# A change to a kernel

A Trainium2 kernel in raw Bass. Each change is traced through the code before it is run; then its result is given, and at the end why.

## The inputs

From the reference program:

~~~python
D_MODEL = 1024
BATCH = 1
SEQ = 256
DEPTH = 2
CHUNK = 64
QBLK = 128
N_ATTN_HEADS = 8
ATTN_HEAD_DIM = 64
N_IDX_HEADS = 8
IDX_HEAD_DIM = 64
TOPK_MAX = 256
N_GLA_HEADS = 4
GLA_HEAD_K = 64
GLA_HEAD_V = 128
GLA_GATE_RANK = 16
GLA_GATE_TAU = 16.0
D_FF = 2816
PLE_DIM = 256
EPS = 1e-6
ATTN_W = N_ATTN_HEADS * ATTN_HEAD_DIM
IDX_Q_W = N_IDX_HEADS * IDX_HEAD_DIM
GLA_K_W = N_GLA_HEADS * GLA_HEAD_K
GLA_V_W = N_GLA_HEADS * GLA_HEAD_V
SPLIT_SIZES = (ATTN_W, ATTN_W, ATTN_W, IDX_Q_W, IDX_HEAD_DIM, N_IDX_HEADS,
               GLA_K_W, GLA_K_W, GLA_V_W, GLA_V_W, GLA_GATE_RANK, D_MODEL, D_MODEL)
W_IN = 5720
kernel_name = "hybrid_dsa_gla_macaron_ple"
_drawn_inputs = setup_inputs
def setup_inputs(seed: int = 0) -> dict:
    key = jax.random.key(seed)
    ks = jax.random.split(key, 24)
    nrm = lambda k, shape, fan: jax.random.normal(k, shape, jnp.float32) * (fan ** -0.5)
    gain = lambda k, shape: 1.0 + 0.01 * jax.random.normal(k, shape, jnp.float32)
    L = DEPTH
    return {
        "x": jax.random.normal(ks[0], (BATCH, SEQ, D_MODEL), jnp.float32),
        "p": jax.random.normal(ks[1], (DEPTH, BATCH, SEQ, PLE_DIM), jnp.float32),
        "w_in": nrm(ks[2], (L, D_MODEL, W_IN), D_MODEL),
        "gla_gate_w2": nrm(ks[3], (L, GLA_GATE_RANK, GLA_K_W), GLA_GATE_RANK),
        "gla_gate_b": 0.1 * jax.random.normal(ks[4], (L, GLA_K_W), jnp.float32),
        "gla_norm": gain(ks[5], (L, GLA_HEAD_V)),
        "w_branch_a": nrm(ks[6], (L, ATTN_W, D_MODEL), ATTN_W),
        "w_branch_b": nrm(ks[7], (L, GLA_V_W, D_MODEL), GLA_V_W),
        "w_out": nrm(ks[8], (L, D_MODEL, D_MODEL), D_MODEL),
        "norm_ff1": gain(ks[9], (L, D_MODEL)),
        "norm_mix": gain(ks[10], (L, D_MODEL)),
        "norm_ff2": gain(ks[11], (L, D_MODEL)),
        "norm_ple": gain(ks[12], (L, D_MODEL)),
        "ff1_w_gate": nrm(ks[13], (L, D_MODEL, D_FF), D_MODEL),
        "ff1_w_up": nrm(ks[14], (L, D_MODEL, D_FF), D_MODEL),
        "ff1_w_down": nrm(ks[15], (L, D_FF, D_MODEL), D_FF),
        "ff2_w_gate": nrm(ks[16], (L, D_MODEL, D_FF), D_MODEL),
        "ff2_w_up": nrm(ks[17], (L, D_MODEL, D_FF), D_MODEL),
        "ff2_w_down": nrm(ks[18], (L, D_FF, D_MODEL), D_FF),
        "ple_w_proj": nrm(ks[19], (L, PLE_DIM, D_MODEL), PLE_DIM),
        "ple_w_gate": nrm(ks[20], (L, D_MODEL, D_MODEL), D_MODEL),
        "norm_final": gain(ks[21], (D_MODEL,)),
    }
def setup_inputs(seed=0):
    import zlib
    import numpy as np
    out = dict(_drawn_inputs(seed))
    spreads = {}
    factors = {'gla_gate_b': 3.043,
     'gla_norm': 8.0,
     'norm_ff1': 4.909,
     'norm_mix': 3.511,
     'norm_ff2': 8.0,
     'norm_ple': 8.0,
     'norm_final': 5.49}
    for name, (base, spread) in spreads.items():
        noise = np.random.default_rng([zlib.crc32(name.encode()), seed]).standard_normal(out[name].shape)
        drawn = base * np.exp(spread * noise) if base else spread * noise
        out[name] = __import__('jax').numpy.asarray(drawn.astype(out[name].dtype))
    for name, factor in factors.items():
        out[name] = (out[name] * factor).astype(out[name].dtype)
    return out
~~~

## The kernel

This version passes the check below. Parts that the changes do not touch are left out, as marked.

~~~python
from contextlib import ExitStack
import numpy as np
import concourse.bass as bass
from concourse import mybir
F32 = mybir.dt.float32
F32R = mybir.dt.float32r
ACT = mybir.ActivationFunctionType
ALU = mybir.AluOpType
AX_X = mybir.AxisListType.X
P = 128
EPS = 1e-6
N_FF = 11
# ... lines 13 to 17 left out
PROJ = FF2 + 3 * N_FF
PGATE = PROJ + 1
CHUNKS = PGATE + 4
# ... lines 21 to 23 left out
LAST_TILES = (5, 7)
UP_BANKS = (6, 7, 0, 1, 2, 3)
SLOTS = 3
T = 256
D = 1024
LO_PLACE = 128
MOVING_PLACE = 192
BEFORE_HB = 96
TURNS = CHUNKS // SLOTS
HEAD_WORDS = 16
# ... lines 34 to 40 stand in the diff
IW_ROW, GA_ROWS = 80, (slice(64, 80), slice(96, 112))
JOBS = ["av0", "av1", "small", "iq0", "iq1", "wi"] + [f"sc{j}" for j in range(8)] + [
    "gq", "gk", "glog0", "glog1", "aq0", "aq1", "ak0", "ak1", "gv0", "gv1", "kdT", "lg0", "lg1", "gr0", "gr1", "U0", "U1"]
for _j in range(7):
    JOBS += [f"mg{_j}", f"pT{_j}", f"lv{_j}0", f"lv{_j}1"]
# ... lines 46 to 50 left out
BANK_OF = {j: i % MIX_BANKS for i, j in enumerate(j for j in JOBS[:JOBS.index("mg0")] if j != "glog1")}
# ... lines 52 to 55 left out
INDEX_OF = {j: sum(1 for i in JOBS[:n] if BANK_OF[i] == BANK_OF[j]) for n, j in enumerate(JOBS)}
# ... lines 57 to 61 left out
FILL_OF = {j: sum(1 for i in FILLED_JOBS[:n + 1] if BANK_OF[i] == BANK_OF[j]) for n, j in enumerate(FILLED_JOBS)}
STEPS = [(qt, r, m) for qt in range(2) for m in range(2) for r in range(2)]
# ... lines 64 to 66 left out
VECTOR_STEPS, SCALAR_STEPS, POOL_STEPS = 65, 8, 14
def hybrid_trunk(nc, a, out):
    L_N = a["gla_gate_w2"].shape[0]
    with ExitStack() as ctx:
        def sb(name, shape, dt=F32):
            line = 16
            held = ctx.enter_context(nc.sbuf_tensor(name, [*shape[:-1], -(-shape[-1] // line) * line], dt))
            return held[(slice(None),) * (len(shape) - 1) + (slice(0, shape[-1]),)]
        def sem(name):
            return ctx.enter_context(nc.semaphore(name))
        psum = ctx.enter_context(nc.psum_tensor("psum", [P, 8, 512], F32))
        bank = [psum[:, b, :] for b in range(8)]
# ... lines 79 to 82 left out
        raw = sb("raw", [P, SLOTS, 2048])
        w_hi = sb("w_hi", [P, SLOTS, 2048], F32R)
        sb("before_w_lo", [P, LO_PLACE // 4])
        w_lo = sb("w_lo", [P, SLOTS, 2048], F32R)
# ... lines 87 to 94 left out
        rb = sb("rb", [P, T])
# ... lines 96 to 98 left out
        diag = total.rearrange("p (a t) -> p a t", a=2)
        ones_r = sb("ones_r", [P, P], F32R)
        ones = ones_r.bitcast(F32)
# ... lines 102 to 104 left out
        gate_sum, gate_act, up_sum, gated_up = (gates[:, 2 * i:2 * i + 2, :] for i in range(4))
# ... lines 106 to 160 left out
        final = gates[:, 8:16, :]
        last_squared = relu[:, 1, :].rearrange("p (c t) -> p c t", t=T)
# ... lines 163 to 167 left out
        def both(t):
            return t.unsqueeze(1).to_broadcast([P, 2, t.shape[-1]])
        def high(pair):
            return psum[:, pair:pair + 2, 0:T]
        landed = [sem(f"landed{s}") for s in range(SLOTS)]
        hi_ready = [sem(f"hi_ready{s}") for s in range(SLOTS)]
        lo_ready = [sem(f"lo_ready{s}") for s in range(SLOTS)]
        chunk_done = [sem(f"chunk_done{s}") for s in range(SLOTS)]
        half_landed = sem("half_landed")
        piece_hi = sem("piece_hi")
        piece_lo = sem("piece_lo")
# ... lines 179 to 189 left out
        h_hi_ready = sem("h_hi_ready")
# ... lines 191 to 198 left out
        rb_sum = sem("rb_sum")
# ... lines 200 to 208 left out
        p_lo = sem("p_lo")
        pgate_scaled = sem("pgate_scaled")
        pgate_tanh = sem("pgate_tanh")
        tile_ready = sem("tile_ready")
        tile_scaled = sem("tile_scaled")
# ... lines 214 to 219 stand in the diff
        filled = [sem(f"filled{b}") for b in range(MIX_BANKS)]
        drained = [sem(f"drained{b}") for b in range(MIX_BANKS)]
        vector_step = sem("vector_step")
        scalar_step = sem("scalar_step")
        pool_step = sem("pool_step")
# ... lines 225 to 246 left out
        stored = sem("stored")
        pe_ticks, dve_ticks, pool_ticks, sp_ticks = (sem(f"{e}_ticks") for e in ("pe", "dve", "pool", "sp"))
# ... lines 249 to 254 left out
        def turn(L, n, g=0):
# ... lines 256 to 264 left out
        def piece(i):
            return slice(512 * i, 512 * i + 512)
        block = ctx.enter_context(nc.Block())
        @block.sync
        def _(sp):
            def chunk(L, n):
                s, t = turn(L, n)
                if L or n >= SLOTS:
                    sp.wait_ge(lo_ready[s], t - 1 + START)
                    wait_stands_alone(sp, sp_ticks)
                at = L * CHUNKS + n
                sp.dma_start(raw[:, s, :], a["weights"][at]).then_inc(landed[s], 16)
            def layer(L, last):
                for n in range(SLOTS, CHUNKS if last else CHUNKS + SLOTS):
                    if n == SMALL + 6:
                        wait_drained(sp, L, "small")
                        wait_stands_alone(sp, sp_ticks)
                        sp.dma_start(ikT[64:128, 0, :], ikT[0:64, 1, :]).then_inc(keys_copied, 16)
                    chunk(L, n)
                    if n == SMALL_LOADS:
                        sp.wait_ge(h_ready, of_norm(L, 0, 4))
                        wait_stands_alone(sp, sp_ticks)
                        sp.dma_start(gains[:, 1:5, :], a["gains"][L, :, 1:5, :]).then_inc(layer_landed, 16)
                        for c in range(2):
                            sp.dma_start(w2[GA_ROWS[c], c * P:(c + 1) * P], a["gla_gate_w2"][L, :, c * P:(c + 1) * P]).then_inc(layer_landed, 16)
                        sp.dma_start(gbias[:, :], a["gla_gate_b"][L].rearrange("(c p) -> p c", p=P),
                                     allow_slow_non_contiguous=True).then_inc(layer_landed, 16)
                        sp.dma_start(gnorm[:, :], a["gla_norm"][L].rearrange("(o n) -> o n", o=1).to_broadcast([P, P])
                                     ).then_inc(layer_landed, 16)
                        if L == 0:
                            sp.dma_start(consts[:, P:], a["consts"][:, P:]).then_inc(masks_landed, 16)
                    if n == FF2 + 8:
                        sp.wait_ge(hidden_lo, L * 22 + 12)
                        wait_stands_alone(sp, sp_ticks)
                        sp.dma_start(p_in, a["p"][L]).then_inc(p_landed, 16)
            for i in range(2):
                part = slice(*X_HALVES[i])
                sp.dma_start(x_all[:, part], a["x"][:, part]).then_inc(x_landed[i], 16)
                half = slice(1024 * i, 1024 * i + 1024)
                sp.dma_start(raw[:, 0, half], a["weights"][0, :, half]).then_inc(landed[0] if i else half_landed, 16)
            chunk(0, 1)
            chunk(0, 2)
            sp.dma_start(ident, a["consts"][:, 0:P]).then_inc(const_landed, 16)
# ... lines 308 to 317 stand in the diff
                s, t = turn(L, n, g)
                pe.wait_ge(lo_ready[s], t + START)
                return s
            def three(o, lh, ll, rh, rl, start, stop):
                pe.matmul(o, lh, rh, start=start, stop=False)
                pe.matmul(o, ll, rh, start=False, stop=False)
                return pe.matmul(o, lh, rl, start=False, stop=stop)
            def by_columns(s, o, h, columns=(0, 1)):
                wh, wl = (w[:, s, :].rearrange("p (k n) -> p k n", n=256) for w in (w_hi, w_lo))
# ... lines 327 to 331 left out
            def pairs(s, first, h, c, ks):
                wh, wl = (w[:, s, :].rearrange("p (k n) -> p k n", n=256) for w in (w_hi, w_lo))
# ... lines 334 to 340 left out
            def by_tokens(s, o, h, ks, first, last, ahead=None):
                wh, wl = (w[:, s, :].rearrange("p (k n) -> p k n", n=512) for w in (w_hi, w_lo))
                for i, k in enumerate(ks):
                    if ahead is not None:
                        ahead(k)
                    for t in range(2):
                        mm = three(o(t), h[0][:, k, t * P:(t + 1) * P], h[1][:, k, t * P:(t + 1) * P],
                                   wh[:, i, :], wl[:, i, :], first and i == 0, last and i == len(ks) - 1)
                return mm.then_inc(chunk_done[s], 1)
            def token_sums(L, k, b):
                pe.wait_ge(sq_added, of_norm(L, k, 4) + START)
                for t in range(2):
                    mm = pe.matmul(bank[b][:, T + t:T + t + 1], total[:, t * P:(t + 1) * P], ones[:, 0:1], start=True, stop=True)
                mm.then_inc(sums_done, 1)
            def spread(L, k, b):
                pe.wait_ge(diag_done, L * 4 + k + 1)
                if L == L_N:
                    pe.matmul(bank[b][:, 0:T], ones[:, :], diag[:, :, :].rearrange("p a t -> p (a t)"), start=True, stop=True
                              ).then_inc(rb_sum, 1)
                    return
                pe.matmul(bank[b][:, 0:T], ones_r[:, :], diag_hi[:, :, :].rearrange("p a t -> p (a t)"), start=True, stop=False)
                pe.matmul(bank[b][:, 0:T], ones_r[:, :], diag_lo[:, :, :].rearrange("p a t -> p (a t)"), start=False, stop=True
                          ).then_inc(rb_sum, 1)
            def ffn(L, off, f, h):
                F = L * 22 + f * 11
                k = 2 * f
                first = L == 0 and f == 0
                s = operands(L, off) if f else turn(L, off)[0]
                for m in range(4):
                    if f == 0 and m < 3:
                        pe.wait_ge(piece_lo, L * 3 + m + 1)
# ... lines 372 to 404 left out
                for c in range(N_FF):
                    s = operands(L, off + DOWN + c)
                    wh, wl = (w[:, s, :].rearrange("p (u n) -> p u n", n=256) for w in (w_hi, w_lo))
# ... lines 408 to 422 left out
            def mix(L):
# ... lines 424 to 430 left out
                def scores(qT_, kT_, name, j):
# ... lines 432 to 435 left out
                    for i in range(2):
                        for r in range(2):
                            rows = slice(64 * r, 64 * r + 64)
# ... lines 439 to 621 left out
                def branch(n, c, xh, xl, i, half):
                    s = operands(L, n + i) if half == 0 else turn(L, n + i)[0]
                    wh, wl = (w[:, s, :].rearrange("p (k n) -> p k n", n=512) for w in (w_hi, w_lo))
                    name = f"{c}{2 * i + half}"
                    wait_free(pe, L, name)
                    for cc in range(2):
                        cs = slice((2 * half + cc) * P, (2 * half + cc + 1) * P)
# ... lines 629 to 631 left out
                    if half == 0:
# ... lines 633 to 635 left out
                def first_branch():
                    s = operands(L, BRA)
                    wh, wl = (w[:, s, :].rearrange("p (k n) -> p k n", n=512) for w in (w_hi, w_lo))
                    wait_free(pe, L, "ya0")
                    wait_drained(pe, L, "mg7")
                    for k in range(4):
                        if k % 2 == 0:
                            wait_drained(pe, L, "oa3" if k else "oa2")
                        for cc in range(2):
                            cs = slice(cc * P, (cc + 1) * P)
# ... lines 646 to 655 left out
                for i in range(2):
                    for half in range(2):
                        branch(BRB, "yb", obT_hi, obT_lo, i, half)
                for i in range(4):
# ... lines 660 to 664 left out
                    if i == 0:
                        for b, (k0, ready) in enumerate(((0, 2), (4, 3), (6, 4))):
# ... lines 667 to 670 left out
                        continue
# ... lines 672 to 674 left out
            def embed(L):
                s = operands(L, PROJ)
                pe.wait_ge(p_lo, L + 1)
                wh, wl = (w[:, s, :].rearrange("p (k n) -> p k n", n=1024) for w in (w_hi, w_lo))
# ... lines 679 to 684 left out
                for i in range(4):
                    s = operands(L, PGATE + i)
# ... lines 687 to 692 left out
                    else:
                        pe.wait_ge(pgate_scaled, L * 4 + 2)
                        pairs(s, LAST_TILES[0], hA, 0, range(8)).then_inc(tile_ready, 1)
                        pairs(s, LAST_TILES[1] - 1, hA, 1, range(8)).then_inc(chunk_done[s], 1)
# ... lines 697 to 700 left out
            for _ in range(WARM):
                pe.matmul(bank[7][:, 0:P], ones[:, :], ones[:, :], start=True, stop=True)
            for L in range(L_N):
                ffn(L, FF1, 0, hB)
                mix(L)
                ffn(L, FF2, 1, hA)
# ... lines 707 to 716 stand in the diff
            spread(L_N, 0, 4)
        @block.scalar
        def _(act):
            steps = [0]
            def step(L, ins):
                ins.then_inc(scalar_step, 1)
                steps[0] += 1
                act.wait_ge(scalar_step, L * SCALAR_STEPS + steps[0])
            def split(L, n, g=0):
                s, t = turn(L, n, g)
                act.wait_ge(landed[s], t * 16)
                act.wait_ge(chunk_done[s], t - 1 + START)
                act.activation(w_hi[:, s, :], raw[:, s, :], ACT.Copy).then_inc(hi_ready[s], 1)
            def chunk_products(L, n, g=0):
                s, t = turn(L, n, g)
                act.wait_ge(chunk_done[s], t + START)
            def squares(L, k, m):
                act.wait_ge(sq_added, of_norm(L, k, m) + START)
                act.activation(squared[:, :, :], x[:, 2 * m:2 * m + 2, :], ACT.Square).then_inc(sq_done, 1)
            def take_pair(L, k, m, h, squares_too=True):
# ... lines 737 to 740 left out
                for c in (2 * m, 2 * m + 1):
                    dst = final[:, c, :] if h is None else h[0][:, c, :]
                    ins = act.activation(dst, x[:, c, :], ACT.Copy, scale=gains[:, k, c:c + 1])
                ins.then_inc(h_hi_ready, 1)
                if squares_too:
                    squares(L, k, m)
            def split_pieces(L, n):
                s, t = turn(L, n)
                act.wait_ge(landed[s], t * 16)
                act.wait_ge(chunk_done[s], t - 1 + START)
                for i in range(4):
                    act.activation(w_hi[:, s, piece(i)], raw[:, s, piece(i)], ACT.Copy).then_inc(piece_hi if i < 3 else hi_ready[s], 1)
            def take_rb(L, k, b):
                act.wait_ge(rb_sum, L * 4 + k + 1)
                act.activation(rb[:, :], bank[b][:, 0:T], ACT.Copy).then_inc(rb_ready, 1)
            def ffn(L, off, f, k, h):
                F = L * 22 + f * 11
# ... lines 758 to 763 stand in the diff
                    act.wait_ge(gate_scaled, F + g + 1)
                    act.activation(gate_act, gate_sum, ACT.Silu).then_inc(silu_done, 1)
                    if g:
                        split(L, n + 4)
                    act.wait_ge(hidden_done, F + g + 1)
                    act.activation(hid[0][:, 2 * g:2 * g + 2, :], gated_up, ACT.Copy).then_inc(hidden_hi, 1)
                for c in range(N_FF):
# ... lines 771 to 774 left out
                    if f == 1 and c == 0:
                        act.wait_ge(p_landed, (L + 1) * 16)
                        act.activation(small_hi[:, 2, :], p_in, ACT.Copy).then_inc(p_hi, 1)
            def take(L, job, dst, func=ACT.Copy, scale=1.0, n=512):
                act.activation(dst, bank[BANK_OF[job]][:, 0:n], func, scale=scale).then_inc(drained[BANK_OF[job]], 1)
            def flat(t):
                return t.rearrange("p a b -> p (a b)")
            def mix(L):
                split(L, MIX + 3)
                take_rb(L, 1, 6)
                chunk_products(L, AV + 1)
                split(L, MIX + 4)
                for t in range(2):
                    take(L, f"av{t}", v[:, t, :], scale=rstd[:, t:t + 1])
                split(L, MIX + 5)
                for i in range(2):
                    chunk_products(L, IQ + i)
# ... lines 792 to 795 left out
                act.activation(wi[:, :, :], bank[BANK_OF["wi"]][:, 0:2 * P].rearrange("p (t c) -> p t c", t=2)[:, :, IW_ROW:IW_ROW + 8], ACT.Copy,
                               scale=float(64 ** -0.5 * 8 ** -0.5)).then_inc(drained[BANK_OF["wi"]], 1)
# ... lines 798 to 814 left out
                step(L, act.activation(decay_abs, zg[:, :], ACT.Abs))
                step(L, act.activation(decay_ln, decay_abs, ACT.Exp, scale=-1.0))
                act.activation(decay_ln, decay_ln, ACT.Ln, bias=1.0).then_inc(gla_exp, 1)
                chunk_products(L, AQ)
                take(L, "aq0", flat(qT[:, 0:2, :]))
                split(L, MIX + 10)
                chunk_products(L, AQ + 1)
# ... lines 822 to 824 left out
                act.activation(qdec[:, :], bcum[:, :], ACT.Exp, scale=1.0 / 16)
                act.activation(dec[:, :], bcum[:, 63:512:64], ACT.Exp, scale=1.0 / 16).then_inc(gla_exp, 1)
                act.wait_ge(lev_dist, L * 7 + 1)
                act.activation(lev[:, :], dist[:, :], ACT.Exp, scale=-1.0 / 16).then_inc(gla_exp, 1)
# ... lines 829 to 831 left out
                chunk_products(L, GV + 1)
                for t in range(2):
                    take(L, f"gv{t}", gv[:, t, :], scale=rstd[:, t:t + 1])
# ... lines 835 to 838 left out
                def exps(j):
# ... lines 840 to 843 left out
                    for i in range(2):
                        ins = act.activation(prob[:, j % 2, i * nk:(i + 1) * nk], relu[:, j % 2, i * nk:(i + 1) * nk], ACT.Exp,
                                             scale=r_eighth[:, STEPS[j][0]:STEPS[j][0] + 1], bias=nmx[:, j % 2, i:i + 1], accum_out=psums[:, j % 2, i:i + 1])
                    ins.then_inc(prob_exp, 1)
                exps(0)
                chunk_products(L, GR + 1)
                for t in range(2):
                    act.activation(gsilu[:, t, :], bank[BANK_OF[f"gr{t}"]][:, :], ACT.Tanh, scale=r_half[:, t:t + 1]).then_inc(gr_tanh, 1)
                exps(1)
                split(L, MIX + 17)
                def round_oa(n):
                    qt, _, m = STEPS[2 * n]
                    wait_filled(act, L, f"oa{n}")
                    act.activation(oa_hi[:, 2 * m:2 * m + 2, qt * P:(qt + 1) * P],
                                   bank[BANK_OF[f"oa{n}"]][:, 0:2 * P].rearrange("p (i q) -> p i q", i=2),
                                   ACT.Copy).then_inc(oa_hi_ready, 1)
# ... lines 860 to 867 left out
                for j in range(8):
                    chunk_products(L, MGA + j)
                    if j == 7:
                        take_prob(7)
                    if j < 6:
                        act.wait_ge(lev_dist, L * 7 + 2 + j)
                        act.wait_ge(lev_ready, L * 8 + 2 + j)
                        step(L, act.activation(lev[:, :], dist[:, :], ACT.Abs))
                        act.activation(lev[:, :], lev[:, :], ACT.Exp, scale=-1.0 / 16).then_inc(gla_exp, 1)
# ... lines 877 to 881 left out
                    act.activation(gate, gate, ACT.Tanh, scale=0.5).then_inc(mix_tanh, 1)
                    if j < 7:
                        take_prob(j)
                for q in range(4):
# ... lines 886 to 889 left out
                    for pair in range(2):
                        h = 2 * pair + hh
                        ins = act.activation(go[:, t, h * P:(h + 1) * P], bank[BANK_OF[f"go{q}"]][:, pair * P:(pair + 1) * P],
                                             ACT.Square, accum_out=gss[:, 4 * t + h:4 * t + h + 1])
                    ins.then_inc(gss_done, 1)
                for t in range(2):
                    wait_filled(act, L, f"gT{t}")
                    act.activation(obT_hi[:, :, t * P:(t + 1) * P], bank[BANK_OF[f"gT{t}"]][:, :].rearrange("p (h t) -> p h t", h=4),
                                   ACT.Copy).then_inc(gT_hi_ready, 1)
                split(L, BRB + 1)
                split(L, WOUT)
                for i in range(4):
                    act.wait_ge(merged, L * 4 + i + 1)
                    act.activation(hB[0][:, 2 * i:2 * i + 2, :], gate_b[:, 2 * i:2 * i + 2, :], ACT.Copy).then_inc(merged_hi, 1)
# ... lines 904 to 910 left out
            def embed(L, last):
                split(L, PROJ + 3)
                take_rb(L, 3, 7)
                for i in range(3):
                    n = PGATE + i
                    act.wait_ge(pgate_scaled, L * 4 + i + 1)
                    act.activation(gate_act, gate_sum, ACT.Tanh, scale=0.5).then_inc(pgate_tanh, 1)
                    if n + 3 == CHUNKS and not last:
                        split_pieces(L, n + 3)
# ... lines 920 to 926 stand in the diff
                        squares(L, 4, 2)
                    act.wait_ge(x_done if c else tile_added, (L * 16 + 16) if c else (L + 1))
                    if last:
                        act.activation(last_squared[:, c, :], x[:, 6 + c, :], ACT.Square).then_inc(last_squares, 1)
                    else:
# ... lines 932 to 937 stand in the diff
                    squares(L, 4, 3)
                    split(L, PGATE + 6)
            start_counts(act, drained)
            def layer(L, last):
                ffn(L, FF1, 0, 1, hA)
                mix(L)
                ffn(L, FF2, 1, 3, hA)
                embed(L, last)
                assert steps[0] == SCALAR_STEPS, steps
                steps[0] = 0
            act.wait_ge(half_ready, 1)
            act.activation(rsum[:, 0, :], half_neg[:, 0:2], ACT.Copy)
            for i in range(2):
                act.wait_ge(x_landed[i], 16)
                for m in (2 * i, 2 * i + 1):
# ... lines 953 to 960 stand in the diff
            for i in range(4):
                act.activation(w_hi[:, 1, piece(i)], raw[:, 1, piece(i)], ACT.Copy).then_inc(next_hi if i < 3 else hi_ready[1], 1)
                if i == 1:
# ... lines 964 to 973 stand in the diff
            def step(L, ins):
                ins.then_inc(pool_step, 1)
                steps[0] += 1
                pool.wait_ge(pool_step, L * POOL_STEPS + steps[0])
            def root(L, out_, done):
                pool.tensor_tensor(out_, out_, half_neg[:, 0:out_.shape[1]], ALU.pow).then_inc(done, 1)
            def norm(L, k, pairs=4):
                for m in range(pairs):
                    pool.wait_ge(sq_done, of_norm(L, k, m + 1))
                    if m == 0:
                        pool.tensor_tensor(total[:, :], squared[:, 0, :], squared[:, 1, :], ALU.add).then_inc(sq_added, 1)
                    else:
                        pool.wait_ge(sq_added, of_norm(L, k, m) + START)
                        step(L, pool.tensor_tensor(total[:, :], total[:, :], squared[:, 0, :], ALU.add))
                        pool.tensor_tensor(total[:, :], total[:, :], squared[:, 1, :], ALU.add).then_inc(sq_added, 1)
# ... lines 989 to 991 left out
            pool.memset(ones[:, :], 1.0).then_inc(ones_ready, 1)
# ... lines 993 to 995 left out
            before = steps[0]
            def layer(L, last):
# ... lines 998 to 1000 left out
                pool.tensor_tensor(klev[:, :], gkT[:, :], lev[:, :], ALU.mult).then_inc(lev_ready, 1)
                pool.tensor_tensor(qdec[:, :], gqT[:, :], qdec[:, :], ALU.mult).then_inc(lev_ready, 1)
                for j in range(7):
                    if j < 6:
                        pool.wait_ge(gla_exp, L * 9 + 4 + j)
                        wait_filled(pool, L, f"lv{j}1" if j else "kdT")
                        pool.tensor_tensor(klev[:, :], gkT[:, :], lev[:, :], ALU.mult)
                        pool.tensor_tensor(qlev[:, :], gqT[:, :], lev[:, :], ALU.mult).then_inc(lev_ready, 1)
                    if j:
                        for hh in range(2):
# ... lines 1011 to 1014 left out
                            pool.tensor_tensor(at, at, masked[:, hh, 0:128].rearrange("p (n w) -> p n w", w=1 << j - 1), ALU.add
                                               ).then_inc(masked_added, 1)
                for t in range(2):
# ... lines 1018 to 1020 left out
                    step(L, pool.tensor_scalar(gr, gss[:, 4 * t:4 * t + 4], 1.0 / P, EPS, ALU.mult, ALU.add))
                    root(L, gr, grstd_done)
                norm(L, 2)
                norm(L, 3)
                norm(L, 4, 3 if last else 4)
                assert steps[0] == POOL_STEPS + before - last, steps
                steps[0] = before
# ... lines 1028 to 1033 stand in the diff
            def step(L, ins):
                ins.then_inc(vector_step, 1)
                steps[0] += 1
                dve.wait_ge(vector_step, L * VECTOR_STEPS + steps[0])
            def split(L, n, g=0):
                s, t = turn(L, n, g)
                dve.wait_ge(hi_ready[s], t)
                dve.tensor_tensor(w_lo[:, s, :], raw[:, s, :], w_hi[:, s, :].bitcast(F32), ALU.subtract).then_inc(lo_ready[s], 1)
            def chunk_products(L, n, g=0):
                s, t = turn(L, n, g)
                dve.wait_ge(chunk_done[s], t + START)
            def split_pieces(L, n):
                s, t = turn(L, n)
                for i in range(4):
                    if i < 3:
                        dve.wait_ge(piece_hi, (L + 1) * 3 + i + 1)
                    else:
                        dve.wait_ge(hi_ready[s], t)
                    dve.tensor_tensor(w_lo[:, s, piece(i)], raw[:, s, piece(i)], w_hi[:, s, piece(i)].bitcast(F32), ALU.subtract
                                      ).then_inc(piece_lo if i < 3 else lo_ready[s], 1)
            def next_piece(i):
                dve.tensor_tensor(w_lo[:, 1, piece(i)], raw[:, 1, piece(i)], w_hi[:, 1, piece(i)].bitcast(F32), ALU.subtract
                                  ).then_inc(next_lo if i < 3 else lo_ready[1], 1)
            def rest_pair(L, k, m, h):
                dve.wait_ge(h_hi_ready, of_norm(L, k, m + 1))
                for c in (2 * m, 2 * m + 1):
                    ins = dve.scalar_tensor_tensor(out=h[1][:, c, :], in0=x[:, c, :], scalar=gains[:, k, c:c + 1],
                                                   in1=h[0][:, c, :].bitcast(F32), op0=ALU.mult, op1=ALU.subtract)
                ins.then_inc(h_ready, 1)
            def add_half(L, m, first):
                xs = x[:, 2 * m:2 * m + 2, :]
                dve.scalar_tensor_tensor(out=xs, in0=high(first), scalar=0.5, in1=xs, op0=ALU.mult, op1=ALU.add
                                         ).then_inc(x_done, 1)
            def mean_square(L, k, b):
                dve.wait_ge(sums_done, L * 4 + k + 1)
                dve.tensor_scalar(mean[:, :], bank[b][:, T:T + 2], 1.0 / D, EPS, ALU.mult, ALU.add).then_inc(mean_done, 1)
                dve.wait_ge(rstd_done, L * 4 + k + 1)
                roots = rstd[:, :].unsqueeze(2).to_broadcast([P, 2, P])
                if L * 4 + k == L_N * 4:
                    dve.tensor_tensor(diag[:, :, :], both(ident), roots, ALU.mult).then_inc(diag_done, 1)
                    return
                dve.tensor_tensor(diag_hi[:, :, :], both(ident), roots, ALU.mult).then_inc(diag_rounded, 1)
                dve.wait_ge(diag_rounded, L * 4 + k + 1)
                for t in range(2):
                    ins = dve.scalar_tensor_tensor(out=diag_lo[:, t, :], in0=ident, scalar=rstd[:, t:t + 1],
                                                   in1=diag_hi[:, t, :].bitcast(F32), op0=ALU.mult, op1=ALU.subtract)
                ins.then_inc(diag_done, 1)
            def products(q):
                return high(2 * q) if q < 2 else tiles(UP_BANKS[(q - 2) % 6])
            def ffn(L, off, f, k, h):
                F = L * 22 + f * 11
                for g in range(N_FF):
# ... lines 1086 to 1093 left out
                    chunk_products(L, n)
                    dve.tensor_tensor(gate_sum, products(2 * g), both(rb), ALU.mult).then_inc(gate_scaled, 1)
                    if g:
                        split(L, n + 3)
                    chunk_products(L, n + 1)
                    dve.tensor_tensor(up_sum, products(2 * g + 1), both(rb), ALU.mult).then_inc(up_scaled, 1)
                    dve.wait_ge(up_scaled, F + g + 1)
                    dve.wait_ge(silu_done, F + g + 1)
                    dve.tensor_tensor(gated_up, up_sum, gate_act, ALU.mult).then_inc(hidden_done, 1)
# ... lines 1103 to 1105 left out
                    dve.tensor_tensor(hid[1][:, 2 * g:2 * g + 2, :], gated_up, hid[0][:, 2 * g:2 * g + 2, :].bitcast(F32),
                                      ALU.subtract).then_inc(hidden_lo, 1)
                for c in range(N_FF):
                    n = off + DOWN + c
                    if c in (2, 5, 8, 10):
# ... lines 1111 to 1113 left out
                        else:
                            chunk_products(L, n)
# ... lines 1116 to 1120 left out
                    if f == 1 and c == 0:
                        dve.wait_ge(p_hi, L + 1)
                        dve.tensor_tensor(small_lo[:, 2, :], p_in, small_hi[:, 2, :].bitcast(F32), ALU.subtract).then_inc(p_lo, 1)
            def tiles(b):
                return bank[b].rearrange("p (c t) -> p c t", t=T)
            def two_tiles(job):
                return tiles(BANK_OF[job])
            def take(L, job, dst):
                dve.tensor_tensor(dst, two_tiles(job), both(rb), ALU.mult).then_inc(drained[BANK_OF[job]], 1)
            def top_k(L, qt, halfway=None):
# ... lines 1131 to 1140 left out
                dve.tensor_scalar(selbias[:, qt, 0:nk], sc, -3.0e38, FAR, ALU.is_ge, ALU.mult).then_inc(selected, 1)
            def mix(L):
# ... lines 1143 to 1151 left out
                dve.tensor_tensor(ikT[:, 1, :], bank[BANK_OF[name]][:, 0:T], rb[:, :], ALU.mult).then_inc(drained[BANK_OF[name]], 1)
# ... lines 1153 to 1156 left out
                for j in range(8):
# ... lines 1158 to 1160 left out
                    for i in range(2):
# ... lines 1162 to 1166 left out
                        else:
                            ins = dve.scalar_tensor_tensor(out=sc, in0=rl, scalar=wi[:, qt, h:h + 1], in1=sc,
# ... lines 1169 to 1176 left out
                dve.scalar_tensor_tensor(out=gqT[:, :].rearrange("p (c t) -> p c t", t=T), in0=two_tiles(name), scalar=0.125, in1=both(rb),
                                         op0=ALU.mult, op1=ALU.mult).then_inc(drained[BANK_OF[name]], 1)
# ... lines 1179 to 1186 left out
                dve.tensor_tensor_scan(bcum[:, :], reset, dist[:, :], 0.0, ALU.mult, ALU.add).then_inc(gla_scan, 1)
                split(L, MIX + 10)
                dve.wait_ge(gla_scan, L + 1)
                def distance(width, at):
                    b = bcum[:, :].rearrange("p (n w) -> p n w", w=width)
                    ref = b[:, :, at:at + 1].to_broadcast([P, 512 // width, width])
                    dve.tensor_tensor(dist[:, :].rearrange("p (n w) -> p n w", w=width), b, ref, ALU.subtract).then_inc(lev_dist, 1)
# ... lines 1194 to 1206 left out
                def mask_logits(j):
# ... lines 1208 to 1219 left out
                    dve.tensor_scalar(nmx[:, j % 2, :], mx[:, j % 2, :], r_less[:, qt:qt + 1], None, ALU.mult).then_inc(logit_ready, 1)
# ... lines 1221 to 1231 left out
                for t in range(2):
                    name = f"gr{t}"
                    dve.wait_ge(gr_tanh, L * 2 + t + 1)
                    dve.scalar_tensor_tensor(out=gsilu[:, t, :], in0=gsilu[:, t, :], scalar=1.0, in1=bank[BANK_OF[name]][:, :],
                                             op0=ALU.add, op1=ALU.mult).then_inc(drained[BANK_OF[name]], 1)
                for t in range(2):
# ... lines 1238 to 1240 left out
                    dve.scalar_tensor_tensor(out=g, in0=g, scalar=r_half[:, t:t + 1], in1=gn, op0=ALU.mult, op1=ALU.mult).then_inc(gsilu_done, 1)
# ... lines 1242 to 1248 left out
                for c, u, job in [(1, u1, "U1"), (2, u0[:, 1, :, :], "U0")]:
                    for pair in range(2):
                        ins = dve.scalar_tensor_tensor(out=state[:, c, pair, :], in0=state[:, c - 1, pair, :],
# ... lines 1252 to 1255 left out
                def rest_oa(n):
# ... lines 1257 to 1259 left out
                    dve.tensor_tensor(oa_lo[at], bank[BANK_OF[f"oa{n}"]][:, 0:2 * P].rearrange("p (i q) -> p i q", i=2),
                                      oa_hi[at].bitcast(F32), ALU.subtract).then_inc(drained[BANK_OF[f"oa{n}"]], 1)
# ... lines 1262 to 1264 left out
                for j in range(8):
# ... lines 1266 to 1271 left out
                    if j < 7:
                        for hh in range(2):
# ... lines 1274 to 1281 left out
                            dve.tensor_tensor(dst.rearrange("p (q t) -> p q t", q=4),
                                              bank[BANK_OF[name]][:, 0:4 * w].rearrange("p (q t) -> p q t", q=4),
                                              mask.unsqueeze(1).to_broadcast([P, 4, w]), ALU.mult
# ... lines 1285 to 1297 left out
                for t in range(2):
                    dve.wait_ge(grstd_done, L * 2 + t + 1)
                    for hh in range(2):
                        name = f"go{2 * t + hh}"
                        for pair in range(2):
                            h = 2 * pair + hh
                            ins = dve.scalar_tensor_tensor(out=go[:, t, h * P:(h + 1) * P],
                                                           in0=bank[BANK_OF[name]][:, pair * P:(pair + 1) * P],
                                                           scalar=grstd[:, 4 * t + h:4 * t + h + 1],
                                                           in1=gsilu[:, t, h * P:(h + 1) * P], op0=ALU.mult, op1=ALU.mult)
                        ins.then_inc(drained[BANK_OF[name]], 1)
                def gate_branch(c, i, gate):
                    name = f"{c}{i}"
                    if i % 2:
                        chunk_products(L, (BRA if c == "ya" else BRB) + i // 2)
# ... lines 1313 to 1316 left out
                    dve.scalar_tensor_tensor(out=g, in0=g, scalar=1.0, in1=high(BANK_OF[name]) if name == "ya0" else two_tiles(name),
                                             op0=ALU.add, op1=ALU.mult).then_inc(drained[BANK_OF[name]], 1)
# ... lines 1319 to 1322 left out
                for t in range(2):
                    dve.wait_ge(gT_hi_ready, L * 2 + t + 1)
                    name = f"gT{t}"
                    dve.tensor_tensor(obT_lo[:, :, t * P:(t + 1) * P], bank[BANK_OF[name]][:, :].rearrange("p (h t) -> p h t", h=4),
                                      obT_hi[:, :, t * P:(t + 1) * P].bitcast(F32), ALU.subtract
# ... lines 1328 to 1332 left out
                for i in range(4):
# ... lines 1334 to 1336 left out
                    dve.tensor_tensor(flat_(gb), flat_(ga), flat_(gb), ALU.add).then_inc(merged, 1)
                    if i % 2:
                        for u in (i - 1, i):
                            dve.wait_ge(merged_hi, L * 4 + u + 1)
                            dve.tensor_tensor(hB[1][:, 2 * u:2 * u + 2, :], gate_b[:, 2 * u:2 * u + 2, :],
                                              hB[0][:, 2 * u:2 * u + 2, :].bitcast(F32), ALU.subtract).then_inc(merged_lo, 1)
                split(L, WOUT + 1)
                split(L, WOUT + 2)
                for i in range(4):
                    chunk_products(L, WOUT + i)
# ... lines 1347 to 1351 left out
            def embed(L, last):
                split(L, PROJ + 3)
                dve.wait_ge(rb_ready, L * 4 + 4)
                for i in range(3):
                    n = PGATE + i
                    chunk_products(L, n)
                    dve.tensor_tensor(gate_sum, tiles(4 + i), both(rb), ALU.mult).then_inc(pgate_scaled, 1)
                    if i and not last:
                        rest_pair(L, 4, i - 1, hB)
                    dve.wait_ge(pgate_tanh, L * 4 + i + 1)
                    step(L, dve.scalar_tensor_tensor(out=gate_act, in0=gate_act, scalar=1.0, in1=tiles(i), op0=ALU.add, op1=ALU.mult))
                    xs = x[:, 2 * i:2 * i + 2, :]
                    dve.scalar_tensor_tensor(out=xs, in0=gate_act, scalar=0.5, in1=xs, op0=ALU.mult, op1=ALU.add).then_inc(x_done, 1)
                    if n + 3 == CHUNKS and not last:
                        split_pieces(L, n + 3)
                    elif n + 3 < CHUNKS:
                        split(L, n + 3)
                def rest_tile(c):
# ... lines 1370 to 1376 stand in the diff
                        dve.wait_ge(tile_ready, L + 1)
                    dve.tensor_tensor(gate_sum[:, c, :], bank[LAST_TILES[c]][:, 0:T], rb[:, :], ALU.mult
                                      ).then_inc(pgate_scaled if c else tile_scaled, 1)
                    if not last:
                        if c:
# ... lines 1382 to 1385 left out
                    g = gate_act[:, c, :]
                    step(L, dve.scalar_tensor_tensor(out=g, in0=g, scalar=1.0, in1=tiles(3)[:, c, :], op0=ALU.add, op1=ALU.mult))
                    xs = x[:, 6 + c, :]
                    dve.scalar_tensor_tensor(out=xs, in0=gate_act[:, c, :], scalar=0.5, in1=xs, op0=ALU.mult, op1=ALU.add
                                             ).then_inc(x_done if c else tile_added, 1)
# ... lines 1391 to 1396 stand in the diff
                    for i in range(4):
                        next_piece(i)
                    split(L, PGATE + 6)
            start_counts(dve, lo_ready)
            def layer(L, last):
                ffn(L, FF1, 0, 1, hA)
# ... lines 1403 to 1409 stand in the diff
                for m in (2 * i, 2 * i + 1):
                    dve.wait_ge(h_hi_ready, of_norm(0, 0, m + 1))
                    for c in (2 * m, 2 * m + 1):
# ... lines 1413 to 1425 stand in the diff
                else:
                    dve.wait_ge(hi_ready[1], 1)
                next_piece(i)
            split(0, 2)
            for L in range(L_N - 1):
                layer(L, False)
# ... lines 1432 to 1439 stand in the diff
def constants():
    s, t = np.arange(P)[:, None], np.arange(P)[None, :]
    parts = [s == t, (s % 64 == t)[:, 0:64]]
    for level in range(1, 7):
        b = 1 << level
        parts.append(((s % 64 // b == t // b) & (s % b < b // 2))[:, 0:64][:, np.arange(64) % b >= b // 2])
# ... lines 1446 to 1501 left out
~~~

## The check

Each version is built for the chip and then run in the instruction-level simulator with its race detector on. The run must end, and the outputs must be finite and agree with the reference within bounds. A version can fail by a data race, a semaphore race, a deadlock, NaN or inf, wrong values, a read of memory that it has not written, or a refusal by the build. The simulator fills memory that was never written with NaN and refuses most reads of bytes that still belong to an earlier tile.

## Change 1, to the kernel above

~~~diff
--- before.py
+++ after.py
@@ -34,7 +34,8 @@
 X_HALVES = ((0, HEAD_WORDS + 4 * T), (HEAD_WORDS + 4 * T, HEAD_WORDS + 8 * T))
 WARM = 18
 SMALL_LOADS = 8
-STORES = (slice(0, 2), slice(2, 4), slice(4, 6), slice(6, 7), slice(7, 8))
+VECTOR_ENDS = (slice(0, 2), slice(2, 4), slice(4, 6))
+POOL_ENDS = (slice(6, 7), slice(7, 8))
 assert CHUNKS % SLOTS == 0
 COL = dict(aq=0, ak=512, av=1024, iq=1536, ik=2048, iw=2112, gq=2120, gk=2376, gv=2632, gr=3144, ga=3656,
            mga=3672, mgb=4696)
@@ -214,6 +215,11 @@
         tile_tanh = sem("tile_tanh")
         tile_added = sem("tile_added")
         tile_hi = sem("tile_hi")
+        end_scaled = sem("end_scaled")
+        end_tanh = sem("end_tanh")
+        end_added = sem("end_added")
+        end_spread = sem("end_spread")
+        out_pool = sem("out_pool")
         last_squares = sem("last_squares")
         final_scaled = sem("final_scaled")
         out_ready = sem("out_ready")
@@ -308,10 +314,18 @@
             for L in range(L_N - 1):
                 layer(L, False)
             layer(L_N - 1, True)
-            for i, tiles in enumerate(STORES):
+            def store(tiles):
+                sp.dma_start(out[:, tiles, :], final[:, tiles, :]).then_inc(stored, 16)
+            for i in range(2):
                 sp.wait_ge(out_ready, i + 1)
-                sp.dma_start(out[:, tiles, :], final[:, tiles, :]).then_inc(stored, 16)
-            sp.wait_ge(stored, 16 * len(STORES))
+                store(VECTOR_ENDS[i])
+            sp.wait_ge(out_pool, 1)
+            store(POOL_ENDS[0])
+            sp.wait_ge(out_ready, 3)
+            store(VECTOR_ENDS[2])
+            sp.wait_ge(out_pool, 2)
+            store(POOL_ENDS[1])
+            sp.wait_ge(stored, 16 * 5)
         @block.tensor
         def _(pe):
             def operands(L, n, g=0):
@@ -707,10 +721,10 @@
                 embed(L)
             pe.wait_ge(sq_added, of_norm(L_N, 0, 3) + START)
             for c in range(3):
-                if c:
-                    pe.wait_ge(last_squares, c)
                 for t in range(2):
                     half = slice(t * P, (t + 1) * P)
+                    if c:
+                        pe.wait_ge(last_squares, c if c == 1 else c + t)
                     mm = pe.matmul(bank[4][:, T + t:T + t + 1], last_squared[:, c - 1, half] if c else total[:, half], ones[:, 0:1],
                                    start=c == 0 and t == 0, stop=c == 2, skip_group_check=True)
             mm.then_inc(sums_done, 1)
@@ -758,6 +772,8 @@
                 for g in range(N_FF):
                     n = off + 2 * g
                     split(L, n + 3)
+                    if n == 0 and L == 0:
+                        squares(0, 0, 3)
                     if g == 0:
                         split(L, n + 4)
                         take_rb(L, 2 * f, 4)
@@ -920,7 +936,7 @@
                     elif n + 3 < CHUNKS or not last:
                         split(L, n + 3)
                     take_pair(L, 4, i, None if last else hB, i < 2)
-                for c in range(2):
+                for c in range(1 if last else 2):
                     act.wait_ge(pgate_scaled if c else tile_scaled, (L * 4 + 4) if c else (L + 1))
                     act.activation(gate_act[:, c, :], gate_sum[:, c, :], ACT.Tanh, scale=0.5).then_inc(pgate_tanh if c else tile_tanh, 1)
                     if c == 0:
@@ -932,6 +948,14 @@
                         act.activation(hB[0][:, 6 + c, :], x[:, 6 + c, :], ACT.Copy, scale=gains[:, 4, 6 + c:7 + c]
                                        ).then_inc(h_hi_ready if c else tile_hi, 1)
                 if last:
+                    for t in range(2):
+                        half = slice(t * P, (t + 1) * P)
+                        act.wait_ge(end_scaled, t + 1)
+                        act.activation(gate_act[:, 1, half], gate_sum[:, 1, half], ACT.Tanh, scale=0.5).then_inc(end_tanh, 1)
+                    for t in range(2):
+                        half = slice(t * P, (t + 1) * P)
+                        act.wait_ge(end_added, t + 1)
+                        act.activation(last_squared[:, 1, half], x[:, 7, half], ACT.Square).then_inc(last_squares, 1)
                     for c in range(2):
                         act.activation(final[:, 6 + c, :], x[:, 6 + c, :], ACT.Copy, scale=gains[:, 4, 6 + c:7 + c]).then_inc(final_scaled, 1)
                 else:
@@ -953,8 +977,11 @@
                     for c in (2 * m, 2 * m + 1):
                         ins = act.activation(hB[0][:, c, :], x[:, c, :], ACT.Copy, scale=first_gains[:, c:c + 1])
                     ins.then_inc(h_hi_ready, 1)
-                act.wait_ge(landed[0] if i else half_landed, 16)
-                for m in (2 * i, 2 * i + 1):
+                    if i == 0 and m == 0:
+                        continue
+                    act.wait_ge(landed[0] if i else half_landed, 16)
+                    if i == 0:
+                        act.activation(w_hi[:, 0, piece(0)], raw[:, 0, piece(0)], ACT.Copy).then_inc(piece_hi, 1)
                     act.activation(w_hi[:, 0, piece(m)], raw[:, 0, piece(m)], ACT.Copy).then_inc(piece_hi if m < 3 else hi_ready[0], 1)
             squares(0, 0, 0)
             act.wait_ge(landed[1], 16)
@@ -964,10 +991,11 @@
                     squares(0, 0, 1)
             split(0, 2)
             squares(0, 0, 2)
-            squares(0, 0, 3)
             for L in range(L_N - 1):
                 layer(L, False)
             layer(L_N - 1, True)
+            act.wait_ge(rb_sum, L_N * 4 + 1)
+            act.activation(rb[:, :], bank[4][:, 0:T], ACT.Copy).then_inc(end_spread, 1)
         @block.gpsimd
         def _(pool):
             steps = [0]
@@ -1028,6 +1056,10 @@
             for L in range(L_N - 1):
                 layer(L, False)
             layer(L_N - 1, True)
+            pool.wait_ge(end_spread, 1)
+            for i, m in enumerate(POOL_ENDS):
+                pool.wait_ge(final_scaled, i + 1)
+                pool.tensor_tensor(final[:, m, :], final[:, m, :], rb[:, :].unsqueeze(1), ALU.mult).then_inc(out_pool, 1)
         @block.vector
         def _(dve):
             steps = [0]
@@ -1370,7 +1402,7 @@
                     dve.wait_ge(h_hi_ready if c else tile_hi, of_norm(L, 4, 4) if c else (L + 1))
                     return dve.scalar_tensor_tensor(out=hB[1][:, 6 + c, :], in0=x[:, 6 + c, :], scalar=gains[:, 4, 6 + c:7 + c],
                                                     in1=hB[0][:, 6 + c, :].bitcast(F32), op0=ALU.mult, op1=ALU.subtract)
-                for c in range(2):
+                for c in range(1 if last else 2):
                     if c:
                         chunk_products(L, PGATE + 3)
                     else:
@@ -1391,6 +1423,16 @@
                 if not last:
                     rest_tile(1).then_inc(h_ready, 1)
                 if last:
+                    chunk_products(L, PGATE + 3)
+                    for t in range(2):
+                        half = slice(t * P, (t + 1) * P)
+                        dve.tensor_tensor(gate_sum[:, 1, half], bank[LAST_TILES[1]][:, half], rb[:, half], ALU.mult).then_inc(end_scaled, 1)
+                    for t in range(2):
+                        half = slice(t * P, (t + 1) * P)
+                        g, xs = gate_act[:, 1, half], x[:, 7, half]
+                        dve.wait_ge(end_tanh, t + 1)
+                        step(L, dve.scalar_tensor_tensor(out=g, in0=g, scalar=1.0, in1=tiles(3)[:, 1, half], op0=ALU.add, op1=ALU.mult))
+                        dve.scalar_tensor_tensor(out=xs, in0=g, scalar=0.5, in1=xs, op0=ALU.mult, op1=ALU.add).then_inc(end_added, 1)
                     mean_square(L, 4, 4)
                 else:
                     dve.wait_ge(hi_ready[turn(L, PGATE + 5)[0]], turn(L, PGATE + 5)[1])
@@ -1403,7 +1445,7 @@
                 mix(L)
                 ffn(L, FF2, 1, 3, hA)
                 embed(L, last)
-                assert steps[0] == VECTOR_STEPS, steps
+                assert steps[0] == VECTOR_STEPS + last, steps
                 steps[0] = 0
             for i in range(2):
                 dve.wait_ge(x_landed[i], 16)
@@ -1413,13 +1455,15 @@
                         ins = dve.scalar_tensor_tensor(out=hB[1][:, c, :], in0=x[:, c, :], scalar=first_gains[:, c:c + 1],
                                                        in1=hB[0][:, c, :].bitcast(F32), op0=ALU.mult, op1=ALU.subtract)
                     ins.then_inc(h_ready, 1)
-                for m in (2 * i, 2 * i + 1):
-                    if m < 3:
-                        dve.wait_ge(piece_hi, m + 1)
-                    else:
-                        dve.wait_ge(hi_ready[0], 1)
-                    dve.tensor_tensor(w_lo[:, 0, piece(m)], raw[:, 0, piece(m)], w_hi[:, 0, piece(m)].bitcast(F32), ALU.subtract
-                                      ).then_inc(piece_lo if m < 3 else lo_ready[0], 1)
+                    if m == 0:
+                        continue
+                    for q in (0, 1) if i == 0 else (m,):
+                        if q < 3:
+                            dve.wait_ge(piece_hi, q + 1)
+                        else:
+                            dve.wait_ge(hi_ready[0], 1)
+                        dve.tensor_tensor(w_lo[:, 0, piece(q)], raw[:, 0, piece(q)], w_hi[:, 0, piece(q)].bitcast(F32), ALU.subtract
+                                          ).then_inc(piece_lo if q < 3 else lo_ready[0], 1)
             for i in range(4):
                 if i < 3:
                     dve.wait_ge(next_hi, i + 1)
@@ -1432,8 +1476,7 @@
             layer(L_N - 1, True)
             dve.wait_ge(rb_sum, L_N * 4 + 1)
             dve.wait_ge(h_hi_ready, of_norm(L_N, 0, 3))
-            dve.wait_ge(final_scaled, 2)
-            for m in STORES:
+            for m in VECTOR_ENDS:
                 n = m.stop - m.start
                 dve.tensor_tensor(final[:, m, :], final[:, m, :], bank[4][:, 0:T].unsqueeze(1).to_broadcast([P, n, T]), ALU.mult
                                   ).then_inc(out_ready, 1)
~~~

### Trace

1. Hunks in the diff's order.
 - `STORES` becomes `VECTOR_ENDS` (tiles 0–5) and `POOL_ENDS` (tiles 6, 7).
 - Five new semaphores: `end_scaled`, `end_tanh`, `end_added`, `end_spread`, `out_pool`.
 - SP tail: five stores from `final`, gated by `out_ready` and `out_pool`.
 - PE: the `last_squares` wait moves inside the `t` loop, with counts 1, 2, 3.
 - ACT ffn: `squares(0, 0, 3)` moves behind the first `split`.
 - ACT embed: the tile loop is shortened when `last`; half-tile tanh and squares are added.
 - ACT prologue: piece order in `w_hi[:, 0]`; the old `squares(0, 0, 3)` is removed.
 - ACT tail: copy of bank 4 into `rb`.
 - Pool tail: scales `final` tiles 6 and 7 by `rb`.
 - DVE embed: half-tile work on bank 7 and bank 3; the step count becomes 66.
 - DVE prologue: the matching piece order.
 - DVE tail: the `final_scaled` wait is dropped; tiles 0–5 only.

2. Prologue pieces. ACT i=0: m=0 writes `hB` pair 0 and continues. m=1 writes pair 1, waits `half_landed` 16, then rounds piece 0 (`piece_hi` 1) and piece 1 (2). i=1: m=2 waits `landed[0]` 16 and rounds piece 2 (3); m=3 rounds piece 3 and raises `hi_ready[0]`. Pieces 0 and 1 are words 0–1023, exactly the first half DMA. DVE: m=1 runs q=0, 1 behind `piece_hi` 1, 2; m=2 runs q=2 behind 3; m=3 runs q=3 behind `hi_ready[0]`. Each piece is written once, and ACT waits on nothing from DVE here. This part closes.

3. Can the moved `squares(0, 0, 3)` be skipped or stall? `n = off + 2 * g` is 0 only if FF1 is 0. The definition of FF1 is left out, but the prologue handles chunks 0, 1 and 2 and ffn goes on with `split(L, n + 3)`, which fits n=0 for the first trip. FF2 lies later, so the call runs once. It now follows `split(0, 3)`, which needs PE to finish chunk 0. PE's `token_sums` needs all four squares; its place in PE's ffn is left out. ACT reads the spread only after `split(L, n + 4)`, so no printed line shows a cycle. The Pool loop still receives its four `sq_done` increments in order, and `squared` stays protected by the `sq_added` wait.

4. Last tile on ACT and DVE. With `last`, both loops run c=0 only. DVE then waits for chunk PGATE+3, writes `gate_sum[:, 1, 0:128]` (`end_scaled` 1) and the other half (2). ACT waits for 1, 2 and writes the `gate_act` halves (`end_tanh` 1, 2). DVE waits for 1, computes in place under `step`, then writes `x[:, 7, 0:128]` (`end_added` 1), and repeats for the second half. ACT squares each half behind `end_added`. No wait points backwards. The old reads of `gate_sum[:, 1]` by ACT are covered by DVE's earlier `pgate_tanh` wait; the old reads of `gate_act` precede the `end_scaled` increments on DVE.

5. Counts. DVE formerly took two steps in this tile loop; now it takes one plus two, so 66 = `VECTOR_STEPS + last`. `last_squares` reaches 1 from c=0, then 2 and 3 from the halves. PE waits 1, 1 for c=1, and 2, 3 for c=2; `c + t` gives those values. The skipped `pgate_scaled`, `pgate_tanh` and `x_done` increments belong to the last layer; the printed consumer of each, ACT's c=1 trip, is also gone. The sums cannot read an unwritten half.

6. Pool operands. `final[:, 6:7, :]` is [P, 1, 256] and `rb.unsqueeze(1)` is [P, 1, 256]; both are in SBUF, which GpSimd may use. ACT raises `final_scaled` 1 and 2 after writing tiles 6 and 7; Pool waits for each. `end_spread` covers `rb`. SP waits `out_pool` 1 and 2 before those stores. DVE no longer touches tiles 6 and 7, so its dropped `final_scaled` wait loses no data for tiles 0–5: those come from `take_pair` and are covered by `h_hi_ready` at `of_norm(L_N, 0, 3)`. SP waits for 5 × 16 on `stored`, matching five DMAs.

7. Does ACT overwrite `rb` while DVE still reads it? DVE's last printed reads of `rb` are the two halves that raise `end_scaled`; ACT has waited for 2. The overwrite also follows `rb_sum`, which follows `diag_done`. It is ordered.

8. Bank 4 at the end. PE's `spread(L_N, 0, 4)` writes `bank[4][:, 0:T]` on 128 partitions and raises `rb_sum` to `L_N * 4 + 1` = 9. ACT: `act.wait_ge(rb_sum, L_N * 4 + 1)`, then `act.activation(rb[:, :], bank[4][:, 0:T], ACT.Copy)`. DVE: `dve.wait_ge(rb_sum, L_N * 4 + 1)`, `dve.wait_ge(h_hi_ready, ...)`, then `tensor_tensor` on `bank[4][:, 0:T]` three times. Is either reader held for the other? `end_spread`, raised by the ACT copy, is awaited by Pool only. DVE's `out_ready` is awaited by SP only. `h_hi_ready` at that count was raised before ACT's last-tile work, so it is already met. The removed `final_scaled` wait would not have ordered them either, because ACT raises it before its bank read.

9. Both engines are therefore released by the same increment, onto the same bank and all four quadrants. The Trainium skill's PSUM page states that ScalarE and VectorE may not access one bank and quadrant at once, that the hardware does not arbitrate, and that a ScalarE read against a VectorE read also raises the collision and returns wrong data. Both being reads does not close the question. In contrast, the shared reads of `gr`, `oa` and `gT` are separated by `gr_tanh`, `oa_hi_ready` and `gT_hi_ready`.

10. Weighing. The prologue, the half tiles, the counts and the Pool scaling all close. The open place is bank 4 in the tail, where ACT's copy and DVE's first multiply start together with nothing ordering them. The forecast is a PSUM bank conflict reported as a race; the remaining doubt is whether the detector counts two readers of one bank.

Verdict before the run: it fails with a data race (chance of passing: 36 in 100).

### Result

The version failed with a data race.

~~~text
PsumBankConflict: PSUM bank conflict (core 0): DVE READ(psum) and the earlier Activation READ(psum) both use PSUM bank 4, partitions 0-31, and nothing orders them: the earlier instruction is Activation instruction #614 and engine DVE is only synchronized with Activation instructions through #611.
Prior Instruction I-12787 : ACT Activation wait:S[rb_sum]>=9 out=[dt.float32@rb_set:[[256, 128], [1, 256]]] in=[dt.float32@psum_set+2048:[[4096, 128], [1, 256]], 0, 1, 0] func=ActivationFunctionType.Copy  update:S[end_spread]++1
Current Instruction I-15070 : DVE TensorTensor wait:S[h_hi_ready]>=35 out=[dt.float32@gates_set+2048:[[4096, 128], [1, 512]]] in=[dt.float32@gates_set+2048:[[4096, 128], [1, 512]], dt.float32@psum_set+2048:[[4096, 128], [0, 2], [1, 256]]] op=AluOpType.mult  update:S[out_ready]++1
~~~

## Trying a fix

Steps 8 and 9 found this fault. Activation #614 is ACT's copy of bank 4 into `rb`; the DVE read is the first `VECTOR_ENDS` multiply. Both follow `rb_sum` 9, so DVE must also await `end_spread`.

~~~diff
--- before.py
+++ after.py
@@ -1477,4 +1477,5 @@
             dve.wait_ge(rb_sum, L_N * 4 + 1)
             dve.wait_ge(h_hi_ready, of_norm(L_N, 0, 3))
+            dve.wait_ge(end_spread, 1)
             for m in VECTOR_ENDS:
                 n = m.stop - m.start
~~~

ACT's bank read raises `end_spread` on completion, so all three DVE multiplies now follow it. ACT's copy waits only for `rb_sum`, which DVE's earlier `mean_square` feeds, so no cycle arises. The count reaches 1 once, and Pool's wait is unaffected. Three waits stand before the multiply, as many as before the change. The remaining risk is a later fault in the new Pool tail that the stop at DVE's read hid. Chance of passing: 91 in 100.

The patched version passed the check.

The run confirms that waiting for the copy removes the conflict and that no second fault showed; the patched version was not run on a chip. The patch cures the fault. It gives up some freedom: in ACT's order the copy follows both `final_scaled` increments, so DVE again waits in effect for what the change had dropped. "DVE must also await `end_spread`" is too strong: ACT waiting for `out_ready` 3 would also order the readers.

## Why change 1 failed

The rule is in the message and on the PSUM page of the Trainium skill: two engines may not use one bank and quadrant unordered, two reads included. In the passing kernel the same DVE reads were safe because ACT did not read bank 4 at the tail. A chip would be harmed when the reads overlap: the page measured this pairing as raising the collision error with wrong data (this kernel on a chip: not run).

The trace in hindsight. The forecast before the first run was right; steps 8 and 9 decided it.

Step 5 is false where it says "the printed consumer of each, ACT's c=1 trip, is also gone": ACT raises `pgate_tanh`, and the printed wait on it is DVE's `dve.wait_ge(pgate_tanh, L * 4 + i + 1)`, whose counts stop at `L * 4 + 3`; the consumer of the skipped fourth increment is not printed. The error does not touch the finding.

Step 3 rests on a guessed FF1 and on left-out PE lines; step 9's claim for `oa` rests on left-out lines of `rest_oa`. The result settles step 10's doubt: the detector counts two readers. The patched version leaves the half tiles, the prologue order and the Pool scaling alone, and passes with them.

To carry over. When a change gives a second engine a read of a PSUM bank and quadrant that another engine already uses, look for an order between the two accesses, by a direct wait or by a chain of waits through other engines. A semaphore of their common producer does not order two readers against each other, and read against read is still a bank conflict.
